# Weight prefetch for the first MoE quad: a second early piece parked in the residual's memory, new ring slot order, first accumulation read from the permuted copy

A Trainium2 kernel in raw Bass, reviewed for correctness before it was run.

## The reference

~~~python
import math
import jax, jax.numpy as jnp
from jax import lax
import numpy as np
D_MODEL = 2048
BATCH = 1
SEQ = 256
DEPTH = 1
CHUNK = 64
D_MIX = D_MODEL
HEAD_DIM = 128
LRU_HEADS = 6
D_LRU = LRU_HEADS * HEAD_DIM
CONV_A = 4
LRU_C = 8.0
CONV_GROUPS = 4
D_CONV = CONV_GROUPS * HEAD_DIM
CONV_B = 3
SB_HEADS = 6
D_SB = SB_HEADS * HEAD_DIM
Q_BLOCK = 128
IN_SPLIT_SIZES = (D_LRU, D_LRU, D_CONV, D_CONV, D_CONV, D_SB, D_SB, D_SB)
D_IN = 2 * D_LRU + 3 * D_CONV + 3 * D_SB
N_GROUPS = 4
EXPERTS_PER_GROUP = 8
N_EXPERTS = N_GROUPS * EXPERTS_PER_GROUP
TOP_K = 2
D_EXPERT = 512
ROW_BLOCK = 128
EPS = 1e-6
kernel_name = 'hymba_style_rglru_shortconv_stickbreak_hiermoe'
def rmsnorm(x, g):
    xf = x.astype(jnp.float32)
    y = xf * lax.rsqrt(jnp.mean(xf * xf, axis=-1, keepdims=True) + EPS)
    return (y * g.astype(jnp.float32)).astype(x.dtype)
def causal_depthwise_conv(x, w):
    k = w.shape[0]
    return lax.conv_general_dilated(x, w[:, None, :].astype(x.dtype), window_strides=(1,),
                                    padding=[(k - 1, 0)],
                                    dimension_numbers=('NWC', 'WIO', 'NWC'),
                                    feature_group_count=x.shape[-1])
def _linear_combine(c1, c2):
    a1, b1 = c1
    a2, b2 = c2
    return a1 * a2, a2 * b1 + b2
def rg_lru(x, w_a, b_a, w_x, b_x, lam):
    bsz, s, _ = x.shape
    xf = x.astype(jnp.float32)
    xh = xf.reshape(bsz, s, LRU_HEADS, HEAD_DIM)
    r = jax.nn.sigmoid(jnp.einsum('bshi,hij->bshj', xh, w_a.astype(jnp.float32)).reshape(bsz, s, D_LRU)
                       + b_a.astype(jnp.float32))
    i = jax.nn.sigmoid(jnp.einsum('bshi,hij->bshj', xh, w_x.astype(jnp.float32)).reshape(bsz, s, D_LRU)
                       + b_x.astype(jnp.float32))
    log_a = -LRU_C * r * jax.nn.softplus(-lam.astype(jnp.float32))
    a = jnp.exp(log_a)
    u = jnp.sqrt(-jnp.expm1(2.0 * log_a)) * (i * xf)
    _, h = lax.associative_scan(_linear_combine, (a, u), axis=1)
    return h.astype(x.dtype)
def stick_breaking_attention(q, k, v):
    s_len = q.shape[2]
    scale = 1.0 / math.sqrt(HEAD_DIM)
    outs = []
    for blk in range(s_len // Q_BLOCK):
        start = blk * Q_BLOCK
        end = start + Q_BLOCK
        qb = q[:, :, start:end]
        kb = k[:, :, :end]
        vb = v[:, :, :end]
        z = jnp.einsum('bhqd,bhkd->bhqk', qb, kb) * scale
        t_pos = start + jnp.arange(Q_BLOCK)[:, None]
        s_pos = jnp.arange(end)[None, :]
        mask = s_pos < t_pos
        log_keep = jnp.where(mask, jax.nn.log_sigmoid(-z), 0.0)
        suffix = lax.cumsum(log_keep, axis=3, reverse=True) - log_keep
        w = jnp.where(mask, jnp.exp(jax.nn.log_sigmoid(z) + suffix), 0.0)
        outs.append(jnp.einsum('bhqk,bhkd->bhqd', w, vb))
    return jnp.concatenate(outs, axis=2)
def hierarchical_moe(h, w_rg, b_rg, w_re, b_re, w_gate, w_up, w_down):
    bsz, s, d = h.shape
    t = bsz * s
    xt = h.reshape(t, d)
    grp_logits = (xt @ w_rg).astype(jnp.float32) + b_rg.astype(jnp.float32)
    grp_prob = jax.nn.softmax(grp_logits, axis=-1)
    g_idx = jnp.argmax(grp_logits, axis=-1)
    p_g = jnp.take_along_axis(grp_prob, g_idx[:, None], axis=-1)[:, 0]
    exp_logits = ((xt @ w_re).astype(jnp.float32) + b_re.astype(jnp.float32)).reshape(t, N_GROUPS, EXPERTS_PER_GROUP)
    in_grp = jnp.take_along_axis(exp_logits, g_idx[:, None, None], axis=1)[:, 0]
    top_p, top_i = lax.top_k(jax.nn.softmax(in_grp, axis=-1), TOP_K)
    top_p = top_p / jnp.sum(top_p, axis=-1, keepdims=True)
    gates = p_g[:, None] * top_p
    expert_ids = g_idx[:, None] * EXPERTS_PER_GROUP + top_i
    tk = t * TOP_K
    flat_e = expert_ids.reshape(tk).astype(jnp.int32)
    flat_g = gates.reshape(tk)
    flat_tok = jnp.repeat(jnp.arange(t, dtype=jnp.int32), TOP_K)
    order = jnp.argsort(flat_e)
    e_sorted = flat_e[order]
    tok_sorted = flat_tok[order]
    g_sorted = flat_g[order]
    counts = jnp.zeros((N_EXPERTS,), jnp.int32).at[flat_e].add(1)
    padded = (counts + ROW_BLOCK - 1) // ROW_BLOCK * ROW_BLOCK
    starts = jnp.cumsum(counts) - counts
    pends = jnp.cumsum(padded)
    pstarts = pends - padded
    dest = pstarts[e_sorted] + (jnp.arange(tk, dtype=jnp.int32) - starts[e_sorted])
    n_blocks = -(-tk // ROW_BLOCK) + N_EXPERTS
    rows = n_blocks * ROW_BLOCK
    x_pad = jnp.zeros((rows, d), xt.dtype).at[dest].set(xt[tok_sorted])
    tok_pad = jnp.full((rows,), t, jnp.int32).at[dest].set(tok_sorted)
    gate_pad = jnp.zeros((rows,), jnp.float32).at[dest].set(g_sorted)
    block_start = jnp.arange(n_blocks, dtype=jnp.int32) * ROW_BLOCK
    block_expert = jnp.minimum(jnp.searchsorted(pends, block_start, side='right'), N_EXPERTS - 1)
    def expert_block(args):
        xb, e = args
        hid = jax.nn.silu(xb @ w_gate[e]) * (xb @ w_up[e])
        return hid @ w_down[e]
    y_pad = lax.map(expert_block, (x_pad.reshape(n_blocks, ROW_BLOCK, d), block_expert))
    y_pad = y_pad.reshape(rows, d) * gate_pad[:, None].astype(y_pad.dtype)
    out = jax.ops.segment_sum(y_pad, tok_pad, num_segments=t + 1)[:t]
    return out.reshape(bsz, s, d)
def setup_inputs(seed: int = 0) -> dict:
    key = jax.random.key(seed)
    ks = jax.random.split(key, 24)
    f32 = jnp.float32
    nrm = lambda k, shape, sc: jax.random.normal(k, shape, f32) * sc
    u = jax.random.uniform(ks[9], (DEPTH, D_LRU), f32, minval=0.9, maxval=0.999)
    sig = u ** (1.0 / LRU_C)
    lam = jnp.log(sig) - jnp.log1p(-sig)
    return {
        'x': jax.random.normal(ks[0], (BATCH, SEQ, D_MODEL), f32),
        'norm_mix': 1.0 + nrm(ks[1], (DEPTH, D_MODEL), 0.1),
        'w_in': nrm(ks[2], (DEPTH, D_MODEL, D_IN), D_MODEL ** -0.5),
        'conv_a_w': nrm(ks[3], (DEPTH, CONV_A, D_LRU), CONV_A ** -0.5),
        'conv_a_b': nrm(ks[4], (DEPTH, D_LRU), 0.02),
        'lru_wa': nrm(ks[5], (DEPTH, LRU_HEADS, HEAD_DIM, HEAD_DIM), HEAD_DIM ** -0.5),
        'lru_ba': nrm(ks[6], (DEPTH, D_LRU), 0.02),
        'lru_wx': nrm(ks[7], (DEPTH, LRU_HEADS, HEAD_DIM, HEAD_DIM), HEAD_DIM ** -0.5),
        'lru_bx': nrm(ks[8], (DEPTH, D_LRU), 0.02),
        'lru_lam': lam,
        'conv_b_w': nrm(ks[10], (DEPTH, CONV_B, D_CONV), CONV_B ** -0.5),
        'q_norm': 1.0 + nrm(ks[11], (DEPTH, HEAD_DIM), 0.1),
        'k_norm': 1.0 + nrm(ks[12], (DEPTH, HEAD_DIM), 0.1),
        'mix_norm': 1.0 + nrm(ks[13], (DEPTH, D_MIX), 0.1),
        'w_out': nrm(ks[14], (DEPTH, D_MIX, D_MODEL), D_MIX ** -0.5),
        'norm_ffn': 1.0 + nrm(ks[15], (DEPTH, D_MODEL), 0.1),
        'w_router_group': nrm(ks[16], (DEPTH, D_MODEL, N_GROUPS), D_MODEL ** -0.5),
        'b_router_group': nrm(ks[17], (DEPTH, N_GROUPS), 0.01),
        'w_router_expert': nrm(ks[18], (DEPTH, D_MODEL, N_EXPERTS), D_MODEL ** -0.5),
        'b_router_expert': nrm(ks[19], (DEPTH, N_EXPERTS), 0.01),
        'w_gate': nrm(ks[20], (DEPTH, N_EXPERTS, D_MODEL, D_EXPERT), D_MODEL ** -0.5),
        'w_up': nrm(ks[21], (DEPTH, N_EXPERTS, D_MODEL, D_EXPERT), D_MODEL ** -0.5),
        'w_down': nrm(ks[22], (DEPTH, N_EXPERTS, D_EXPERT, D_MODEL), D_EXPERT ** -0.5),
    }
def reference(x, norm_mix, w_in, conv_a_w, conv_a_b, lru_wa, lru_ba, lru_wx, lru_bx, lru_lam,
              conv_b_w, q_norm, k_norm, mix_norm, w_out, norm_ffn, w_router_group, b_router_group,
              w_router_expert, b_router_expert, w_gate, w_up, w_down):
    bsz, s, _ = x.shape
    split_idx = [int(c) for c in np.cumsum(IN_SPLIT_SIZES)[:-1]]
    for l in range(DEPTH):
        h = rmsnorm(x, norm_mix[l])
        proj = h @ w_in[l]
        xa, ga, bg, cg, xb, q, k, v = jnp.split(proj, split_idx, axis=-1)
        xa = causal_depthwise_conv(xa, conv_a_w[l]) + conv_a_b[l].astype(xa.dtype)
        ya = rg_lru(xa, lru_wa[l], lru_ba[l], lru_wx[l], lru_bx[l], lru_lam[l]) * jax.nn.gelu(ga)
        yb = bg * causal_depthwise_conv(cg * xb, conv_b_w[l])
        to_heads = lambda z: z.reshape(bsz, s, SB_HEADS, HEAD_DIM).transpose(0, 2, 1, 3).astype(jnp.float32)
        qh = to_heads(rmsnorm(q.reshape(bsz, s, SB_HEADS, HEAD_DIM), q_norm[l]))
        kh = to_heads(rmsnorm(k.reshape(bsz, s, SB_HEADS, HEAD_DIM), k_norm[l]))
        vh = to_heads(v)
        yc = stick_breaking_attention(qh, kh, vh).transpose(0, 2, 1, 3).reshape(bsz, s, D_SB).astype(x.dtype)
        y = jnp.concatenate([ya, yb, yc], axis=-1)
        y = rmsnorm(y.reshape(bsz, s, D_MIX // HEAD_DIM, HEAD_DIM), jnp.ones((HEAD_DIM,), jnp.float32))
        y = y.reshape(bsz, s, D_MIX) * mix_norm[l].astype(y.dtype)
        x = x + y @ w_out[l]
        h2 = rmsnorm(x, norm_ffn[l])
        x = x + hierarchical_moe(h2, w_router_group[l], b_router_group[l], w_router_expert[l],
                                 b_router_expert[l], w_gate[l], w_up[l], w_down[l])
    return x
_drawn_inputs = setup_inputs
def setup_inputs(seed=0):
    import zlib
    import numpy as np
    out = dict(_drawn_inputs(seed))
    spreads = {}
    factors = {'lru_ba': 8.0, 'lru_bx': 8.0, 'b_router_group': 8.0, 'b_router_expert': 4.225}
    for name, (base, spread) in spreads.items():
        noise = np.random.default_rng([zlib.crc32(name.encode()), seed]).standard_normal(out[name].shape)
        drawn = base * np.exp(spread * noise) if base else spread * noise
        out[name] = __import__('jax').numpy.asarray(drawn.astype(out[name].dtype))
    for name, factor in factors.items():
        out[name] = (out[name] * factor).astype(out[name].dtype)
    return out
~~~

## The kernel before

This version passed the check below.

Parts that the change does not touch are left out, as marked.

~~~python
from contextlib import ExitStack
import numpy as np
import concourse.bass as bass
from concourse import mybir
F32 = mybir.dt.float32
F32R = mybir.dt.float32r
BF16 = mybir.dt.bfloat16
I32 = mybir.dt.int32
ALU = mybir.AluOpType
ACT = mybir.ActivationFunctionType
AX = mybir.AxisListType.X
P = 128
EPS = 1e-6
MASKED = -1e30
LRU_C = 8.0
def hymba_layer(nc, x, norm_mix, w_in, conv_a_w, conv_a_b, lru_wa, lru_ba, lru_wx, lru_bx, lru_lam,
                conv_b_w, q_norm, k_norm, mix_norm, w_out, norm_ffn, w_router_group, b_router_group,
                w_router_expert, b_router_expert, w_gate, w_up, w_down, out):
    _, SEQ, D = x.shape
    TILES = SEQ // P
    KC = D // P
    CONV_A, D_LRU = conv_a_w.shape[1:]
    CONV_B, D_CONV = conv_b_w.shape[1:]
    HA, HB = D_LRU // P, D_CONV // P
    HC = (w_in.shape[2] - 2 * D_LRU - 3 * D_CONV) // 3 // P
    NG = w_router_group.shape[2]
    NE = w_router_expert.shape[2]
    EG = NE // NG
    F = w_gate.shape[3]
    FC = F // P
    assert (TILES, KC, FC, HA, HB, HC) == (2, 16, 4, 6, 4, 6)
    PW = 256
    PIECE = KC * PW * 4
    MIX_RING, MOE_RING = 4, 8
    BLK_XA, BLK_GA, BLK_BG = 0, HA, 2 * HA
    BLK_CG, BLK_XB = BLK_BG + HB, BLK_BG + 2 * HB
    BLK_Q = BLK_BG + 3 * HB
    BLK_K, BLK_V = BLK_Q + HC, BLK_Q + 2 * HC
# ... lines 39 to 42 left out
    N_IN = len(order)
    N_OUT = D // PW
    N_MIX = N_IN + N_OUT
    S_XA, S_V, S_GA, S_XB, S_CG, S_BG = 6, 9, 12, 15, 17, 19
    Y_ORDER = (3, 0, 1, 2)
    PARTS = 6
    SLOTS = 32
    QI = 4
    QUADS = NE // QI
    XQ = 4
    NX = XQ * QI
    NI = NE + NX + QI
    H = KC // 2
    DB = D // 4
# ... lines 57 to 63 left out
    with ExitStack() as ctx:
        def sem(name):
            return ctx.enter_context(nc.semaphore(name))
        base = 16512
        def at(name, shape, dt, offset):
            return nc.alloc_sbuf_tensor_at(name, [P] + shape, dt, offset=base + offset)
        o_proj = 6 * PIECE + TILES * D * 4 + 2 * KC * SEQ * 4
        w_split = at("w_split", [4, 4, 2, PW], F32R, 4 * PIECE)
        w_hi, w_lo = w_split[:, :, :, 0, :], w_split[:, :, :, 1, :]
        ring_at = [(i - 1) % MIX_RING * PIECE for i in range(MIX_RING)] + [i * PIECE for i in (4, 5)] + [o_proj + 16 * SEQ * 4 + i * PIECE for i in range(2)]
        ring = [at(f"ring{i}", [KC * PW], F32, ring_at[i]) for i in range(MOE_RING)]
        twin = [at(f"twin{j}", [2 * KC * PW], F32, ring_at[i]) for j, i in enumerate((6, 1, 3, 4))]
        o = 6 * PIECE
        x_acc = at("x_acc", [TILES, D], F32, o)
        conv_a = at("conv_a", [HA, SEQ], F32, o)
        lru_u = at("lru_u", [HA, SEQ], F32, o + HA * SEQ * 4)
        o += TILES * D * 4
        hT = at("hT", [KC, 2, SEQ], F32R, o)
        hT_hi, hT_lo = hT[:, :, 0, :], hT[:, :, 1, :]
        y_parts = at("y_parts", [KC, 2, SEQ], F32R, o)
        y_hi, y_lo = y_parts[:, :, 0, :], y_parts[:, :, 1, :]
        x_exp = at("x_exp", [KC, QI * SLOTS], F32, o)
        o += 8192
        gate_sb = at("gate_sb", [F], F32, o)
        up_sb = at("up_sb", [F], F32, o + 2048)
        silu_sb = at("silu_sb", [FC, SLOTS], F32, o + 4096)
        hidT = at("hidT", [FC, SLOTS], F32, o + 4608)
# ... lines 91 to 94 left out
        o += KC * SEQ * 4 - 8192
        starter = at("starter", [KC * PW], F32, o)
        y_item1 = at("y_item1", [DB], F32, o)
        give1 = at("give1", [TILES, P], F32, o + 2048)
        o += KC * SEQ * 4
        h_tok = at("h_tok", [TILES, D], F32, o)
        squares_x = at("squares_x", [TILES, D], F32, o + TILES * D * 4)
        proj = at("proj", [BLK_V, SEQ], F32, o)
        x2_perm = at("x2_perm", [TILES, KC, P], F32, o)
        lru_w = at("lru_w", [2, HA, P], F32, o + BLK_BG * SEQ * 4)
        lru_a = at("lru_a", [HA, SEQ], F32, o + BLK_BG * SEQ * 4)
# ... lines 106 to 122 left out
        NR = NG + NE
        HALF = P // 2
# ... lines 125 to 145 left out
        squares = at("squares", [TILES, PW], F32, o + 2688)
        y_item0 = at("y_item0", [DB], F32, o + 2688)
        gain_mix = at("gain_mix", [KC], F32, o + 2688 + 2048)
        table_scratch = at("table_scratch", [8], F32, o + 2688 + 2112)
# ... lines 150 to 153 left out
        R_CA, R_CAB = 0, CONV_A * HA
        R_BA, R_BX, R_LAM = R_CAB + HA, R_CAB + 2 * HA, R_CAB + 3 * HA
        R_CB = R_LAM + HA
        R_MIX = R_CB + CONV_B * HB
        R_Q, R_K = R_MIX + KC, R_MIX + KC + 1
        R_FFN = R_K + 1
        R_ALL = R_FFN + KC
# ... lines 161 to 168 left out
        PARS = 16 * len(prm_sources)
        ROUTER_PARS = 16 * 5
        banks = ctx.enter_context(nc.psum_tensor("banks", [P, 8, 512], F32))
        bank = [banks[:, i, :] for i in range(8)]
        AUX = 4
        HEAD_ACT = (D // 2, D // 2 + D // 8)
        b_gate, b_up, b_fold = bank[0], bank[1], bank[2]
        b_down = bank[3]
        b_gath, b_up_fold, b_comb = [bank[4], bank[5]], bank[4], bank[4:8]
        x_in, par_in, router_in = [sem(f"x_in{t}") for t in range(TILES)], sem("par_in"), sem("router_in")
        lru_in, x_again, out_done = sem("lru_in"), sem("x_again"), sem("out_done")
        piece_in = [sem(f"piece_in{i}") for i in range(MOE_RING)]
        starter_in = sem("starter_in")
        consts_ready = sem("consts_ready")
        hi_ready, lo_ready = sem("hi_ready"), sem("lo_ready")
        quarter_used = sem("quarter_used")
        cross_out, proj_free = sem("cross_out"), sem("proj_free")
        aux_full, aux_free = sem("aux_full"), sem("aux_free")
        act_step, dve_step, pool_step = sem("act_step"), sem("dve_step"), sem("pool_step")
        ssq_ready, var_ready, std_ready = sem("ssq_ready"), sem("var_ready"), sem("std_ready")
        gain_in, rstd1_ready = sem("gain_in"), sem("rstd1_ready")
        head_sum, head_std = sem("head_sum"), sem("head_std")
        gain_full, gain_ready, h_late = sem("gain_full"), sem("gain_ready"), sem("h_late")
        head_w = [sem(f"head_w{k}") for k in range(3)]
        h0_ready, h1_ready, hT_full = sem("h0_ready"), sem("h1_ready"), sem("hT_full")
# ... lines 194 to 208 left out
        y_hi_ready = sem("y_hi_ready")
        ssq2_ready = sem("ssq2_ready")
        x2_perm_ready = sem("x2_perm_ready")
        x2T_full, x2T_ready, x2T_used = sem("x2T_full"), sem("x2T_ready"), sem("x2T_used")
        logitsT_full, logitsT_ready = sem("logitsT_full"), sem("logitsT_ready")
        logits_full, e_ready, sub_ready = sem("logits_full"), sem("e_ready"), sem("sub_ready")
        sel_ready, rank_full = sem("sel_ready"), sem("rank_full")
        table_ready = sem("table_ready")
        piece_used = sem("piece_used")
        gate_folded, fold_full, further_done = sem("gate_folded"), sem("fold_full"), sem("further_done")
        gate_out, up_out = sem("gate_out"), sem("up_out")
        silu_ready, hid_ready = sem("silu_ready"), sem("hid_ready")
        y_out_act, y_out_dve = sem("y_out_act"), sem("y_out_dve")
        comb_full, acc_done = sem("comb_full"), sem("acc_done")
        gath_full, gath_out = sem("gath_full"), sem("gath_out")
        chosen_made, pick_ready, pick_gate_ready = sem("chosen_made"), sem("pick_ready"), sem("pick_gate_ready")
        give_full, give_ready = sem("give_full"), sem("give_ready")
        MOE_ORDER = [6, 7] + [(N_MIX + i) % MIX_RING for i in range(MIX_RING)] + [4, 5]
        MIX_USES = [len(range(i, N_MIX, MIX_RING)) for i in range(MIX_RING)] + [0] * 4
        PER_QUAD = PARTS * QI
        assert PER_QUAD % MOE_RING == 0
        STARTER = MOE_RING
        def slot_of(m):
            return m if m <= STARTER else (m - STARTER - 1) % MOE_RING
        def place_of(k, i):
            return MOE_ORDER[slot_of(PARTS * k + i)]
        def begun(m):
            return m == STARTER
        def uses_of(m):
            return len([e for e in range(m + 1) if not begun(e) and slot_of(e) == slot_of(m)])
        def slot_user(s):
            return max(m for m in range(PER_QUAD) if not begun(m) and slot_of(m) == s)
        def twin_of(k, part):
            return (3 * k + part) % (MOE_RING // 2)
        def half_place(q, k, part, h):
            return MOE_ORDER[2 * twin_of(k, part) + h]
        def half_landed(q, k, part, h):
            if h == 1:
                s = 2 * twin_of(k, part) + h
                return 16 * (uses_of(slot_user(s)) + 1 + MIX_USES[half_place(q, k, part, h)])
            return q * (16 * PER_QUAD // MOE_RING) + 16 * ((3 * k + part) // (MOE_RING // 2) + 1
                                                           + MIX_USES[half_place(q, k, part, h)])
        def apart(q, k, part):
            return closing_quad(q) and k == QI - 1 and part >= 1
        def first_piece(k, part, h):
            return PARTS * k + ((part + 2 * h) if part < 2 else 4 + h)
        def half_of(q, k, part, h):
            if first_quad(q):
                m = first_piece(k, part, h)
                return starter[:, :] if begun(m) else ring[MOE_ORDER[slot_of(m)]][:, :]
            if apart(q, k, part):
                return ring[half_place(q, k, part, h)][:, :]
            return twin[twin_of(k, part)][:, h * KC * PW:(h + 1) * KC * PW]
        def half_order(q):
            return [(0, 0), (1, 0), (0, 1), (1, 1)] if first_quad(q) else [(0, 0), (0, 1), (1, 0), (1, 1)]
        def piece_source(i, e):
            if i < 4:
                return (w_gate_p, w_up_p)[i % 2][e][:, (i // 2) * H:(i // 2 + 1) * H, :]
            return w_down_p[e][:, (i - 4) * (FC // 2):(i - 3) * (FC // 2), :]
        def first_quad(q):
            return isinstance(q, int) and q == 0
        def second_quad(q):
            return isinstance(q, int) and q == 1
        def closing_quad(q):
            return isinstance(q, int) and q == QUADS - 1
        U_PRM = 0
        U_QK = 1
        U_Z = U_QK + HC
        U_LRU = U_Z + HC
        U_WT = U_LRU + HA
        U_PV = U_WT + HC
        U_YC = U_PV + HC // 2
        U_YA = U_YC + HC // 2
        U_YB = U_YA + HA // 2
        U_END = U_YB + HB // 2
        def aux(u):
            return bank[AUX + u % 4]
        def main_part(n):
            return banks[:, 2 * (n % 2):2 * (n % 2) + 2, 0:PW]
        def cross_part(n):
            return banks[:, 2 * (n % 2):2 * (n % 2) + 2, PW:2 * PW]
        def proj_place(n):
            if order[n] < BLK_V:
                return proj[:, order[n]:order[n] + 2, :]
            c0 = (order[n] - BLK_V) * P
# ... lines 294 to 296 left out
        Y_RUNS = {3: [(3, 12, 16)], 0: [(5, 0, 4)], 1: [(7, 4, 8)], 2: [(3, 10, 12), (8, 8, 10)]}
        block = ctx.enter_context(nc.Block())
        @block.sync
        def _(sp):
# ... lines 301 to 303 left out
            def parameters():
                sp.wait_ge(consts_ready, 1)
                for r, src in prm_sources:
                    sp.dma_start(prm_rows[r:r + src.shape[0], :], src).then_inc(par_in, 16)
            def router_parameters():
                sp.dma_start(w_rt[:, :, 0:NG], w_router_group[0].rearrange("(c p) g -> p c g", p=P)).then_inc(router_in, 16)
# ... lines 310 to 315 left out
                sp.dma_start(lru_w[:, 1], lru_wx[0].rearrange("h i j -> i h j")).then_inc(lru_in, 16)
            for n in range(N_MIX):
                if n >= MIX_RING:
                    sp.wait_ge(lo_ready, 4 * (n - MIX_RING) + 4)
                dst = ring[n % MIX_RING][:, :].rearrange("p (c n) -> p c n", c=KC)
                if n < N_IN:
                    src = w_in_p[:, :, order[n] * P:order[n] * P + PW]
                else:
                    src = w_out_p[:, :, (n - N_IN) * PW:(n - N_IN + 1) * PW]
                if n == 0:
                    for k in range(4):
                        sp.dma_start(dst[:, 4 * k:4 * k + 4, :], src[:, 4 * k:4 * k + 4, :]).then_inc(
                            head_w[k] if k < 3 else piece_in[0], 16)
                else:
                    sp.dma_start(dst, src).then_inc(piece_in[n % MIX_RING], 16)
                if n == 1:
                    parameters()
                if n == MIX_RING - 1:
                    router_parameters()
                if n == N_IN + 1:
                    sp.wait_ge(lru_out, 1)
                    for t in range(TILES):
                        sp.dma_start(x_acc[:, t, :], x_t[t]).then_inc(x_again, 16)
            def quad(q, n_extra=None):
                def item_pieces(k, e):
                    for i in range(PARTS):
                        m = PARTS * k + i
                        if m < 2:
                            sp.wait_ge(y_split, 4)
                        elif m < 6:
                            sp.wait_ge(lo_ready, 4 * (N_MIX - 6 + m) + 4)
                        elif m == 6:
                            sp.wait_ge(quarter_used, 4 * N_MIX - 2)
                        elif m <= STARTER:
                            sp.wait_ge(quarter_used, 4 * N_MIX)
                        else:
                            sp.wait_ge(piece_used, m - STARTER if m <= STARTER + MOE_RING else m - MOE_RING + 1)
                        src = piece_source(i, e)
                        dst = starter if begun(m) else ring[place_of(k, i)]
                        sp.dma_start(dst[:, :].rearrange("p (c n) -> p c n", n=src.shape[2]),
                                     src).then_inc(starter_in if begun(m) else piece_in[place_of(k, i)], 16)
                def item_twins(k, e):
                    for part, whole in enumerate((w_gate_p, w_up_p, w_down_p)):
                        j = twin_of(k, part)
                        width = F if part < 2 else D
                        if second_quad(q) and 3 * k + part < 4:
                            sp.wait_ge(piece_used, max(slot_user(2 * j), slot_user(2 * j + 1)) + 1)
                        else:
                            sp.wait_ge(piece_used, q * PER_QUAD + 2 * (3 * k + part) - 6)
                        if apart(q, k, part):
                            for h in range(2):
                                place = MOE_ORDER[2 * j + h]
                                sp.dma_start(ring[place][:, :].rearrange("p (c n) -> p c n", n=width),
                                             piece_source((part + 2 * h) if part < 2 else 4 + h, e)).then_inc(
                                                 piece_in[place], 16)
                        else:
                            sp.dma_start(twin[j][:, :].rearrange("p (c n) -> p c n", n=width),
                                         whole[e]).then_inc(piece_in[MOE_ORDER[2 * j]], 16)
                for k in range(QI):
                    if first_quad(q):
                        item_pieces(k, q * QI + k)
                    elif n_extra is None:
                        item_twins(k, q * QI + k)
                    else:
                        with sp.If(n_extra > (q - QUADS) * QI + k):
                            item_twins(k, sp.value_load(tab[0:1, bass.ds((q - QUADS) * QI + (k + 2), 1)],
                                                         min_val=0, max_val=NE - 1))
            quad(0)
            quad(1)
            with sp.Fori(2, QUADS - 1) as q:
                quad(q)
            quad(QUADS - 1)
            sp.wait_ge(table_ready, 1)
            n_extra = sp.value_load(tab[0:1, 0:1], min_val=0, max_val=NX - 1)
# ... lines 390 to 394 left out
            for b in range(8):
                t, n = b // 4, b % 4
                sp.wait_ge(acc_done, (NE - 1) * 8 + (b + 1))
                sp.dma_start(out_t[t][:, n * DB:(n + 1) * DB], x_acc[:, t, n * DB:(n + 1) * DB]).then_inc(out_done, 16)
            sp.wait_ge(out_done, 16 * 8)
        @block.gpsimd
        def _(pool):
# ... lines 402 to 438 left out
            for t in range(TILES):
                pool.wait_ge(rstd1_ready, t + 1)
                for k in range(2, 4):
                    d = slice(k * D // 4, (k + 1) * D // 4)
                    pool.tensor_scalar(h_tok[:, t, d], x_acc[:, t, d], ssq[:, t, 2:3], None,
                                       ALU.mult).then_inc(h_late, 1)
            def square_blocks(dst, src, ready):
                pool.tensor_tensor(dst, src, src, ALU.mult).then_inc(ready, 1)
            for j in range(HC):
                pool.wait_ge(proj_free, j + 1)
# ... lines 449 to 477 left out
            for k in range(N_OUT):
                pool.wait_ge(proj_free, N_IN + k + 1)
                rows = slice(k * PW // KC, (k + 1) * PW // KC)
                for t in range(TILES):
                    ins = pool.tensor_copy(x2_perm[:, t, :, rows].rearrange("p c k -> p k c"),
                                           x_acc[:, t, k * PW:(k + 1) * PW].rearrange("p (k c) -> p k c", c=KC))
                ins.then_inc(x2_perm_ready, 1)
        @block.scalar
        def _(act):
# ... lines 487 to 527 left out
            def split_high(n, quarters=range(4)):
                if 0 in quarters and n > 0:
                    act.wait_ge(piece_in[n % MIX_RING], 16 * (n // MIX_RING + 1))
                for k in quarters:
                    g = 4 * n + k
                    if n == 0:
                        act.wait_ge(head_w[k] if k < 3 else piece_in[0], 16)
                    if g >= 4:
                        act.wait_ge(quarter_used, g - 3)
                    kk = k if n < N_IN else Y_ORDER[k]
                    src = ring[n % MIX_RING][:, kk * 4 * PW:(kk + 1) * 4 * PW].rearrange("p (c n) -> p c n", c=4)
                    act.activation(w_hi[:, k], src, ACT.Copy).then_inc(hi_ready, 1)
            def empty_projection(n):
                act.wait_ge(quarter_used, 4 * n + 4)
# ... lines 542 to 571 left out
            def lru_gates(heads):
                for h in heads:
# ... lines 574 to 577 left out
                    act.activation(lru_u[:, h, :], aux(u)[:, SEQ:2 * SEQ], ACT.Sigmoid,
                                   bias=prm[:, R_BX + h:R_BX + h + 1]).then_inc(aux_free, 1)
            def norm_log(uses, dst):
                for j, u in enumerate(uses):
                    act.wait_ge(aux_full, u + 1)
                    act.activation(dst[:, 2 * j:2 * j + 2, :], aux(u)[:, :].rearrange("p (h k) -> p h k", h=2),
                                   ACT.Ln, scale=1.0 / P, bias=c_eps[:, 0:1]).then_inc(aux_free, 1)
            def norm_exp(uses, dst):
                act.wait_ge(aux_free, uses[-1] + 1)
                for j in range(len(uses)):
# ... lines 588 to 596 left out
            def after_residual(k):
                act.wait_ge(proj_free, N_IN + k + 1)
                if k > 0:
                    act.wait_ge(ssq2_ready, k)
                for t in range(TILES):
                    ins = act.activation(squares[:, t, :], x_acc[:, t, k * PW:(k + 1) * PW], ACT.Square,
                                         accum_out=ssq[:, t, 4 + k:5 + k])
                ins.then_inc(ssq2_ready, 1)
            def transposed_x2(k):
                act.wait_ge(x2T_full, k + 1)
                if k >= 2:
                    act.wait_ge(x2T_used, k - 1)
# ... lines 609 to 706 left out
            def item_step(q, k):
                i = q * QI + k
                begins = first_quad(q) and k == 0
                act.wait_ge(piece_used, i * PARTS + half_order(q).index((0, 1)) + 1)
                if not begins:
                    act.wait_ge(fold_full, i)
# ... lines 713 to 722 left out
                act.activation(give[k % 2][:, :, :], b_fold[:, 2 * P:4 * P].rearrange("p (t s) -> p t s", t=TILES),
                               ACT.Copy).then_inc(give_ready, 1)
                act.wait_ge(piece_used, i * PARTS + 6)
                act.activation(y_item[k % 2][0:P // 2, :], b_down[0:P // 2, :], ACT.Copy).then_inc(y_out_act, 1)
            def quad(q, n_extra=None):
                for k in range(QI):
                    if n_extra is None:
# ... lines 730 to 744 left out
        def _(dve):
# ... lines 746 to 774 left out
            for k in range(2):
                d = slice(k * D // 4, (k + 1) * D // 4)
                dve.tensor_scalar(h_tok[:, 1, d], x_acc[:, 1, d], ssq[:, 1, 2:3], None, ALU.mult).then_inc(h1_ready, 1)
            def hT_low(quarter):
                if quarter == 0:
# ... lines 780 to 801 left out
            def split_low(n, quarters=range(4)):
                for k in quarters:
# ... lines 804 to 808 left out
                    src = ring[n % MIX_RING][:, kk * 4 * PW:(kk + 1) * 4 * PW].rearrange("p (c n) -> p c n", c=4)
                    dve.tensor_tensor(w_lo[:, k], src, w_hi[:, k].bitcast(F32), ALU.subtract).then_inc(lo_ready, 1)
            def add_projection(n):
                dve.wait_ge(cross_out, n + 1)
                dve.tensor_tensor(proj_place(n), proj_place(n), main_part(n), ALU.add).then_inc(proj_free, 1)
            def normalise_qk(pairs):
                for j in pairs:
# ... lines 816 to 821 left out
                    ins.then_inc(qk_ready, 1)
            def causal_conv(dst, src, taps, tap_col, bias_col, heads, dst0, src0):
                for h in heads:
                    d, s = dst[:, dst0 + h, :], src[:, src0 + h, :]
# ... lines 826 to 874 left out
            def residual(k):
# ... lines 876 to 879 left out
                ordered(dve.tensor_tensor(dst, dst, main_part(N_IN + k), ALU.add))
                dve.tensor_tensor(dst, dst, cross_part(N_IN + k), ALU.add).then_inc(proj_free, 1)
            y_, w_ = proj[:, BLK_XA:BLK_XA + HA, :], conv_a[:, :, :]
            for n in range(N_MIX):
# ... lines 884 to 945 left out
            residual(N_OUT - 1)
            dve.wait_ge(ssq2_ready, N_OUT)
            ordered(dve.tensor_reduce(ssq[:, :, 0:1], ssq[:, :, 4:4 + N_OUT], AX, ALU.add))
            dve.tensor_scalar(ssq[:, :, 1:2], ssq[:, :, 0:1], 1.0 / D, EPS, ALU.mult, ALU.add).then_inc(var_ready, 1)
# ... lines 950 to 953 left out
            TT = TILES
# ... lines 955 to 1046 left out
            M = NX + QI
# ... lines 1048 to 1071 left out
            def rank_further_items(t):
# ... lines 1073 to 1078 left out
                ordered(dve.tensor_reduce(gate_item[:, t, NE:NE + M], cr, AX, ALU.add))
            further = [count_further_items, fill_table, lambda: rank_further_items(0), lambda: rank_further_items(1)]
            def gather_out(q):
                for b in range(4):
                    dve.wait_ge(gath_full, q * 4 + (b + 1))
                    if not first_quad(q) and b == 0:
                        dve.wait_ge(piece_used, q * PER_QUAD - 2)
                    dve.tensor_tensor(x_exp[:, 4 * b:4 * b + 4, :],
                                      b_gath[b % 2][:, :].rearrange("p (c s) -> p c s", c=4),
                                      gain_ffn[:, 4 * b:4 * b + 4].unsqueeze(2).to_broadcast([P, 4, P]),
                                      ALU.mult).then_inc(gath_out, 1)
            def accumulate(i, t):
                for n in range(4):
                    dve.wait_ge(comb_full, i * 8 + (4 * t + n + 1))
                    dst = x_acc[:, t, n * DB:(n + 1) * DB]
                    dve.tensor_tensor(dst, dst, b_comb[n][:, :], ALU.add).then_inc(acc_done, 1)
            def item_step(q, k, further_quad=False):
                i = q * QI + k
                begins = first_quad(q) and k == 0
                if not begins and not further_quad:
                    accumulate(i - 1, 0)
                    accumulate(i - 1, 1)
                dve.wait_ge(piece_used, i * PARTS + 4)
                if not begins:
                    dve.wait_ge(fold_full, i)
                dve.tensor_copy(up_sb[:, :].rearrange("p (f k) -> p f k", f=FC),
                                b_up[:, :].rearrange("p (k f) -> p f k", f=FC)).then_inc(up_out, 1)
                dve.wait_ge(silu_ready, i + 1)
                if not begins:
                    dve.wait_ge(piece_used, i * PARTS)
                dve.wait_ge(fold_full, i + 1)
                dve.tensor_tensor(hidT[:, :, :], silu_sb[:, :, :],
                                  b_up_fold[:, 0:P].rearrange("p (f s) -> p f s", f=FC),
                                  ALU.mult).then_inc(hid_ready, 1)
                dve.wait_ge(piece_used, i * PARTS + 6)
                dve.tensor_copy(y_item[k % 2][P // 2:P, :], b_down[P // 2:P, :]).then_inc(y_out_dve, 1)
                if further_quad:
                    accumulate(i, 0)
                    accumulate(i, 1)
            def quad(q, n_extra=None):
                if n_extra is not None:
                    dve.wait_ge(give_full, q * QI)
                    choose(q, q + 1)
                    choose_gates(q)
                gather_out(q)
                if n_extra is None and not closing_quad(q):
                    choose(q + 1, q + 2)
                for k in range(QI):
                    if n_extra is None:
                        item_step(q, k)
                        if first_quad(q):
                            further[k]()
                    else:
                        with dve.If(n_extra > (q - QUADS) * QI + k):
                            item_step(q, k, True)
                if n_extra is None and not closing_quad(q):
                    dve.wait_ge(give_full, (q + 1) * QI)
                    choose_gates(q + 1)
            quad(0)
            with dve.Fori(1, QUADS - 1) as q:
                quad(q)
            quad(QUADS - 1)
            accumulate(NE - 1, 0)
            accumulate(NE - 1, 1)
# ... lines 1143 to 1149 left out
        def _(pe):
# ... lines 1151 to 1174 left out
            def piece(n, parity, kind):
                if not (isinstance(n, int) and n < 2):
                    pe.wait_ge(proj_free, n - 1)
                for k in range(4):
                    if isinstance(n, int) and n == 0 and k < 2:
                        transpose_h(0, k + 2)
                        transpose_h(1, k + 2)
                    pe.wait_ge(lo_ready, n * 4 + (k + 1))
                    if isinstance(n, int) and n == 0:
                        pe.wait_ge(hT_ready, 2 * k + 2)
# ... lines 1185 to 1295 left out
            def transpose_x2(k):
# ... lines 1297 to 1301 left out
                for c in range(2):
                    for t in range(TILES):
                        ins = pe.transpose(bank[AUX + k % 2][:, c * SEQ + t * P:c * SEQ + (t + 1) * P],
                                           x_acc[:, t, (2 * k + c) * P:(2 * k + c + 1) * P], ident[:, :])
                ins.then_inc(x2T_full, 1)
            def logits(k):
                pe.wait_ge(x2T_ready, k + 1)
                for c in range(2):
                    first = (2 * k + c) * NR
                    ins = pe.matmul(logits_bank[HALF * c:HALF * (c + 1), 0:SEQ], w_rt_all[:, first:first + HALF],
                                    x2T[:, k % 2, c, :], start=(k == 0), stop=(k == N_OUT - 1))
                ins.then_inc(x2T_used if k < N_OUT - 1 else logitsT_full, 1)
            pe.wait_ge(router_in, ROUTER_PARS)
            for k in range(N_OUT):
                piece(N_IN + k, (N_IN + k) % 2, "y")
                if k >= 1:
                    transpose_x2(k - 1)
                if k >= 2:
                    logits(k - 2)
            transpose_x2(N_OUT - 1)
            logits(N_OUT - 2)
            logits(N_OUT - 1)
            pe.wait_ge(logitsT_ready, 1)
            for t in range(TILES):
# ... lines 1326 to 1331 left out
            pe.matmul(bank[5][:, NE:2 * NE], ones_b[:, :], sel_b[:, 0, :], start=True, stop=False)
            pe.matmul(bank[5][:, NE:2 * NE], before[:, :], sel_b[:, 1, :], start=False, stop=True)
            pe.matmul(bank[5][:, 2 * NE:3 * NE], ones_b[:, :], sel_b[:, 0, :], start=True, stop=False)
            pe.matmul(bank[5][:, 2 * NE:3 * NE], ones_b[:, :], sel_b[:, 1, :], start=False, stop=True).then_inc(rank_full, 1)
            keep_clock(bank[0], 10)
            def outputs_written(i):
                pe.wait_ge(y_out_act, i)
                pe.wait_ge(y_out_dve, i)
            def landed(q, k, part, h):
                if first_quad(q):
                    m = first_piece(k, part, h)
                    if begun(m):
                        pe.wait_ge(starter_in, 16)
                    else:
                        pe.wait_ge(piece_in[MOE_ORDER[slot_of(m)]], 16 * (uses_of(m) + MIX_USES[MOE_ORDER[slot_of(m)]]))
                elif h == 0 or apart(q, k, part):
                    pe.wait_ge(piece_in[half_place(q, k, part, h)], half_landed(q, k, part, h))
            def combine(i, t, par):
                outputs_written(i + 1)
                pe.wait_ge(give_ready, i + 1)
                for n in range(4):
                    if t == 1:
                        pe.wait_ge(acc_done, i * 8 + n + 1)
                    elif not (isinstance(i, int) and i == 0):
                        pe.wait_ge(acc_done, i * 8 + n - 3)
                    rows = slice(SLOTS * n, SLOTS * (n + 1))
                    pe.matmul(b_comb[n][:, :], give[par][rows, t, :], y_item[par][rows, :],
                              start=True, stop=True).then_inc(comb_full, 1)
            def gather(q, blocks=range(4), further_quad=False):
                if first_quad(q):
                    pe.wait_ge(x2_perm_ready, N_OUT)
                pe.wait_ge(pick_ready, q + 1)
                if not first_quad(q):
                    pe.wait_ge(acc_done, (q * QI - (0 if further_quad else 1)) * 8)
                for b in blocks:
                    if not (first_quad(q) and b < 2):
                        pe.wait_ge(gath_out, q * 4 + (b - 1))
                    for c in range(4):
                        for t in range(TILES):
                            ins = pe.matmul(b_gath[b % 2][:, c * P:(c + 1) * P], x2_perm[:, t, 4 * b + c, :],
                                            pick[:, t].rearrange("p i s -> p (i s)"), start=(t == 0), stop=(t == 1))
                    ins.then_inc(gath_full, 1)
            def item_step(q, k, further_quad=False):
                i = q * QI + k
                begins = first_quad(q) and k == 0
                ends = closing_quad(q) and k == QI - 1
                defers = not begins and not further_quad
# ... lines 1379 to 1385 left out
                for step, (part, h) in enumerate(half_order(q)):
# ... lines 1387 to 1393 left out
                    for cc in range(H):
# ... lines 1395 to 1398 left out
                        ins = pe.matmul(dst[SLOTS * j:SLOTS * (j + 1), :], x_exp[:, c, cols],
                                        weights[:, cc * F:(cc + 1) * F], start=(c < 4), stop=(c >= KC - 4))
                    ins.then_inc(piece_used, 1)
                    if step == 0 and defers:
                        if k == 0:
# ... lines 1404 to 1420 left out
                if defers:
                    pe.wait_ge(acc_done, i * 8 - 3)
                elif further_quad:
                    pe.wait_ge(acc_done, i * 8)
                if k == 0:
                    pe.wait_ge(gath_out, q * 4 + 4)
# ... lines 1427 to 1432 left out
                for h in range(2):
# ... lines 1434 to 1437 left out
                    for ff in range(FC // 2):
                        f = h * (FC // 2) + ff
                        for n in range(4):
                            ins = pe.matmul(b_down[SLOTS * n:SLOTS * (n + 1), :], hidT[:, f, :],
                                            weights[:, ff * D + n * DB:ff * D + (n + 1) * DB],
                                            start=(f == 0), stop=(f == FC - 1))
                    ins.then_inc(piece_used, 1)
                if further_quad:
                    combine(i, 0, k % 2)
                    combine(i, 1, k % 2)
            def quad(q, n_extra=None):
                if first_quad(q):
                    gather(q, range(2))
# ... lines 1451 to 1470 left out
_INS = ['x', 'norm_mix', 'w_in', 'conv_a_w', 'conv_a_b', 'lru_wa', 'lru_ba', 'lru_wx', 'lru_bx', 'lru_lam',
        'conv_b_w', 'q_norm', 'k_norm', 'mix_norm', 'w_out', 'norm_ffn', 'w_router_group', 'b_router_group',
        'w_router_expert', 'b_router_expert', 'w_gate', 'w_up', 'w_down']
def kernel(**inputs):
# ... lines 1475 to 1478 left out
    for name in _INS:
        a = np.ascontiguousarray(inputs[name])
        arrays[f"in_{name}"] = a
        args.append(nc.dram_tensor(f"in_{name}", a.shape, mybir.dt.from_np(a.dtype), kind="ExternalInput").ap())
    args.append(nc.dram_tensor("out_0", inputs["x"].shape, F32, kind="ExternalOutput").ap())
# ... lines 1484 to 1487 left out
~~~

## The change

The change gets one more weight piece on chip before the first expert starts. Once the residual has been copied, transposed and squared, the bytes of `x_acc` stand idle until the first accumulation, so the last down half of item 0 (`LODGER`) is loaded there. The first accumulation then takes the residual from `x2_perm` and writes fresh sums into `x_acc`. The slot, twin and semaphore arithmetic is shifted to match, and the DVE's further-item bookkeeping moves into the time when the PE computes the down projection.

~~~diff
--- before.py
+++ after.py
@@ -74,8 +74,9 @@
         ring = [at(f"ring{i}", [KC * PW], F32, ring_at[i]) for i in range(MOE_RING)]
         twin = [at(f"twin{j}", [2 * KC * PW], F32, ring_at[i]) for j, i in enumerate((6, 1, 3, 4))]
         o = 6 * PIECE
         x_acc = at("x_acc", [TILES, D], F32, o)
+        lodger = at("lodger", [KC * PW], F32, o)
         conv_a = at("conv_a", [HA, SEQ], F32, o)
         lru_u = at("lru_u", [HA, SEQ], F32, o + HA * SEQ * 4)
         o += TILES * D * 4
         hT = at("hT", [KC, 2, SEQ], F32R, o)
@@ -177,9 +178,9 @@
         b_gath, b_up_fold, b_comb = [bank[4], bank[5]], bank[4], bank[4:8]
         x_in, par_in, router_in = [sem(f"x_in{t}") for t in range(TILES)], sem("par_in"), sem("router_in")
         lru_in, x_again, out_done = sem("lru_in"), sem("x_again"), sem("out_done")
         piece_in = [sem(f"piece_in{i}") for i in range(MOE_RING)]
-        starter_in = sem("starter_in")
+        starter_in, lodger_in = sem("starter_in"), sem("lodger_in")
         consts_ready = sem("consts_ready")
         hi_ready, lo_ready = sem("hi_ready"), sem("lo_ready")
         quarter_used = sem("quarter_used")
         cross_out, proj_free = sem("cross_out"), sem("proj_free")
@@ -226,37 +227,41 @@
         MOE_ORDER = [6, 7] + [(N_MIX + i) % MIX_RING for i in range(MIX_RING)] + [4, 5]
         MIX_USES = [len(range(i, N_MIX, MIX_RING)) for i in range(MIX_RING)] + [0] * 4
         PER_QUAD = PARTS * QI
         assert PER_QUAD % MOE_RING == 0
-        STARTER = MOE_RING
+        LODGER, STARTER = PARTS - 1, MOE_RING + 1
+        AHEAD = [m for m in range(MOE_RING + 2) if m != LODGER] + [LODGER]
         def slot_of(m):
-            return m if m <= STARTER else (m - STARTER - 1) % MOE_RING
+            return AHEAD.index(m) if m < MOE_RING + 2 else (m - MOE_RING - 2) % MOE_RING
         def place_of(k, i):
             return MOE_ORDER[slot_of(PARTS * k + i)]
         def begun(m):
-            return m == STARTER
+            return m in (LODGER, STARTER)
         def uses_of(m):
             return len([e for e in range(m + 1) if not begun(e) and slot_of(e) == slot_of(m)])
         def slot_user(s):
             return max(m for m in range(PER_QUAD) if not begun(m) and slot_of(m) == s)
         def twin_of(k, part):
-            return (3 * k + part) % (MOE_RING // 2)
+            return (3 * k + part + MOE_RING // 2 - 1) % (MOE_RING // 2)
         def half_place(q, k, part, h):
             return MOE_ORDER[2 * twin_of(k, part) + h]
         def half_landed(q, k, part, h):
             if h == 1:
                 s = 2 * twin_of(k, part) + h
                 return 16 * (uses_of(slot_user(s)) + 1 + MIX_USES[half_place(q, k, part, h)])
-            return q * (16 * PER_QUAD // MOE_RING) + 16 * ((3 * k + part) // (MOE_RING // 2) + 1
-                                                           + MIX_USES[half_place(q, k, part, h)])
+            first_uses = uses_of(slot_user(2 * twin_of(k, part)))
+            return (q - 1) * (16 * PER_QUAD // MOE_RING) + 16 * ((3 * k + part) // (MOE_RING // 2) + 1 + first_uses
+                                                                 + MIX_USES[half_place(q, k, part, h)])
         def apart(q, k, part):
             return closing_quad(q) and k == QI - 1 and part >= 1
         def first_piece(k, part, h):
             return PARTS * k + ((part + 2 * h) if part < 2 else 4 + h)
         def half_of(q, k, part, h):
             if first_quad(q):
                 m = first_piece(k, part, h)
-                return starter[:, :] if begun(m) else ring[MOE_ORDER[slot_of(m)]][:, :]
+                if begun(m):
+                    return (starter if m == STARTER else lodger)[:, :]
+                return ring[MOE_ORDER[slot_of(m)]][:, :]
             if apart(q, k, part):
                 return ring[half_place(q, k, part, h)][:, :]
             return twin[twin_of(k, part)][:, h * KC * PW:(h + 1) * KC * PW]
         def half_order(q):
@@ -336,25 +341,34 @@
                     sp.wait_ge(lru_out, 1)
                     for t in range(TILES):
                         sp.dma_start(x_acc[:, t, :], x_t[t]).then_inc(x_again, 16)
             def quad(q, n_extra=None):
-                def item_pieces(k, e):
-                    for i in range(PARTS):
-                        m = PARTS * k + i
-                        if m < 2:
+                def first_pieces(order):
+                    for m in order:
+                        k, i = m // PARTS, m % PARTS
+                        if slot_of(m) < 2 and m < MOE_RING:
                             sp.wait_ge(y_split, 4)
-                        elif m < 6:
-                            sp.wait_ge(lo_ready, 4 * (N_MIX - 6 + m) + 4)
-                        elif m == 6:
+                        elif m < PARTS + 1 and m != LODGER:
+                            sp.wait_ge(lo_ready, 4 * (N_MIX - 6 + slot_of(m)) + 4)
+                        elif m == PARTS + 1:
                             sp.wait_ge(quarter_used, 4 * N_MIX - 2)
-                        elif m <= STARTER:
+                        elif m in (MOE_RING, STARTER):
                             sp.wait_ge(quarter_used, 4 * N_MIX)
+                        elif m == LODGER:
+                            sp.wait_ge(x2_perm_ready, N_OUT)
+                            sp.wait_ge(x2T_full, N_OUT)
+                            sp.wait_ge(ssq2_ready, N_OUT)
                         else:
-                            sp.wait_ge(piece_used, m - STARTER if m <= STARTER + MOE_RING else m - MOE_RING + 1)
-                        src = piece_source(i, e)
-                        dst = starter if begun(m) else ring[place_of(k, i)]
+                            sp.wait_ge(piece_used, max(e for e in range(m) if not begun(e) and slot_of(e) == slot_of(m)) + 1)
+                        src = piece_source(i, k)
+                        if m == LODGER:
+                            dst, landed_in = lodger, lodger_in
+                        elif m == STARTER:
+                            dst, landed_in = starter, starter_in
+                        else:
+                            dst, landed_in = ring[place_of(k, i)], piece_in[place_of(k, i)]
                         sp.dma_start(dst[:, :].rearrange("p (c n) -> p c n", n=src.shape[2]),
-                                     src).then_inc(starter_in if begun(m) else piece_in[place_of(k, i)], 16)
+                                     src).then_inc(landed_in, 16)
                 def item_twins(k, e):
                     for part, whole in enumerate((w_gate_p, w_up_p, w_down_p)):
                         j = twin_of(k, part)
                         width = F if part < 2 else D
@@ -370,12 +384,13 @@
                                                  piece_in[place], 16)
                         else:
                             sp.dma_start(twin[j][:, :].rearrange("p (c n) -> p c n", n=width),
                                          whole[e]).then_inc(piece_in[MOE_ORDER[2 * j]], 16)
+                if first_quad(q):
+                    first_pieces(AHEAD + list(range(MOE_RING + 2, PER_QUAD)))
+                    return
                 for k in range(QI):
-                    if first_quad(q):
-                        item_pieces(k, q * QI + k)
-                    elif n_extra is None:
+                    if n_extra is None:
                         item_twins(k, q * QI + k)
                     else:
                         with sp.If(n_extra > (q - QUADS) * QI + k):
                             item_twins(k, sp.value_load(tab[0:1, bass.ds((q - QUADS) * QI + (k + 2), 1)],
@@ -1090,9 +1105,19 @@
             def accumulate(i, t):
                 for n in range(4):
                     dve.wait_ge(comb_full, i * 8 + (4 * t + n + 1))
                     dst = x_acc[:, t, n * DB:(n + 1) * DB]
-                    dve.tensor_tensor(dst, dst, b_comb[n][:, :], ALU.add).then_inc(acc_done, 1)
+                    if isinstance(i, int) and i == 0:
+                        if t == 0 and n == 0:
+                            dve.wait_ge(x2_perm_ready, N_OUT)
+                            dve.wait_ge(piece_used, LODGER + 1)
+                        rows = slice(n * DB // KC, (n + 1) * DB // KC)
+                        ins = dve.tensor_tensor(dst.rearrange("p (k c) -> p k c", c=KC),
+                                                x2_perm[:, t, :, rows].rearrange("p c k -> p k c"),
+                                                b_comb[n][:, :].rearrange("p (k c) -> p k c", c=KC), ALU.add)
+                    else:
+                        ins = dve.tensor_tensor(dst, dst, b_comb[n][:, :], ALU.add)
+                    ins.then_inc(acc_done, 1)
             def item_step(q, k, further_quad=False):
                 i = q * QI + k
                 begins = first_quad(q) and k == 0
                 if not begins and not further_quad:
@@ -1109,8 +1134,10 @@
                 dve.wait_ge(fold_full, i + 1)
                 dve.tensor_tensor(hidT[:, :, :], silu_sb[:, :, :],
                                   b_up_fold[:, 0:P].rearrange("p (f s) -> p f s", f=FC),
                                   ALU.mult).then_inc(hid_ready, 1)
+                if first_quad(q):
+                    further[k]()
                 dve.wait_ge(piece_used, i * PARTS + 6)
                 dve.tensor_copy(y_item[k % 2][P // 2:P, :], b_down[P // 2:P, :]).then_inc(y_out_dve, 1)
                 if further_quad:
                     accumulate(i, 0)
@@ -1125,10 +1152,8 @@
                     choose(q + 1, q + 2)
                 for k in range(QI):
                     if n_extra is None:
                         item_step(q, k)
-                        if first_quad(q):
-                            further[k]()
                     else:
                         with dve.If(n_extra > (q - QUADS) * QI + k):
                             item_step(q, k, True)
                 if n_extra is None and not closing_quad(q):
@@ -1340,9 +1365,9 @@
             def landed(q, k, part, h):
                 if first_quad(q):
                     m = first_piece(k, part, h)
                     if begun(m):
-                        pe.wait_ge(starter_in, 16)
+                        pe.wait_ge(starter_in if m == STARTER else lodger_in, 16)
                     else:
                         pe.wait_ge(piece_in[MOE_ORDER[slot_of(m)]], 16 * (uses_of(m) + MIX_USES[MOE_ORDER[slot_of(m)]]))
                 elif h == 0 or apart(q, k, part):
                     pe.wait_ge(piece_in[half_place(q, k, part, h)], half_landed(q, k, part, h))
~~~

## The check

The check is the build for the chip, then a run in the instruction-level simulator with its race detector on. The run must end, and the outputs must be finite and agree with the reference within bounds. The ways it can end:

A. it passes
B. a data race: two accesses to the same memory (SBUF, PSUM or DRAM) that nothing orders, a PSUM bank conflict among them
C. a semaphore race: a wait that different increments can meet, or an increment or clear that is not ordered with a wait and can change what the wait sees
D. deadlock or hang: instructions wait on each other for ever, whether the build finds the cycle, the simulator stops, or the run times out
E. NaN or inf turns up in an output or on the way
F. wrong values: finite, but they differ from the reference by more than the check allows
G. a read of memory that was never written or still holds another tile's data, or an access out of bounds
H. the build refuses the kernel: no space, an operand or instruction that the hardware rules do not allow, or a check of the builder such as low-precision accumulation
I. the chip stops the program with an error

## The review, before the run

**Lodger against the residual (highest risk).** `lodger` is `KC * PW * 4` = 16384 bytes, exactly `TILES * D * 4`, at `x_acc`'s offset.
- The visible readers of the finished residual are Pool's copy, the PE transposes and ACT's squares. The load waits for all three: `x2_perm_ready, N_OUT`, `x2T_full, N_OUT` and `ssq2_ready, N_OUT`. Each semaphore has one incrementing engine and reaches 8. The DVE residual writes precede them through `proj_free`.
- The PE reads the lodger after `lodger_in` reaches 16.
- The DVE overwrites it only after `piece_used, LODGER + 1` = 6, which is the down half with m = 5.
- All eight (t, n) blocks of `x_acc` are written by `accumulate(0, …)`, so no weight bytes survive into the sum.

**Layout of the first accumulation.** Pool stores element d = 16k + c at `x2_perm[:, t, c, k]`. For block n, `rows` is 32n to 32n+32, and the view `p c k -> p k c` is [128, 32, 16]. The destination and the PSUM operand, split as `(k c)`, have the same shape and order. Only one operand is in PSUM. Gathers need `x2_perm` in every quad, so it stays intact. `i` is a Python int at this call.

**Slots.** `AHEAD` = 0,1,2,3,4,6,7,8,9,5.
- Ring slots 0–7 first hold m = 0,1,2,3,4,6,7,8. From m = 10 on, the slot is (m−10)%8.
- The waits for m = 2,3,4,6 are `lo_ready` of mix pieces 25–28, at places 1,2,3,0, which match `MOE_ORDER`.
- m = 7 takes the first half of `w_split` after 114 quarters; m = 8 takes the second after 116.
- Reuse waits run 1,2,3,4,5,7,8,9 for m = 10–17 and 11–16 for m = 18–23. Each is the previous occupant plus one.
- Every early piece, m = 5 included, is issued before the queue first waits on `piece_used`, so there is no cycle.

**Twins.** The last first-quad users of slots 0–7 are 18,19,20,21,22,23,16,17. The rotated `twin_of` visits twins 3,0,1,2 and waits for 18,20,22,24. With s = 3k + part, later waits `24q + 2s − 6` still name the use four parts earlier, because 12 parts per quad is a multiple of four.

**Landing counts.** Even slots 0,2,4 have three first-quad uses and slot 6 has two. `first_uses` plus `(q - 1) * 48` gives the right totals. Part 0 of quad 1 on place 4 waits for 48, its third load. In the closing quad, part 1 on place 1 waits for 7+3+18+3 loads, and odd places 2 and 0 wait for 11 and 12. All agree with the DMAs issued.

**Starter (least trust).** `STARTER` is now m = 9, item 1's second up half, and `give1` and `y_item1` lie inside its bytes.
- `y_item1` waits for `piece_used` 12, so it is safe.
- ACT enters item 1 at `piece_used` 9, while the starter is read until 10. The `give1` write is therefore safe only if something between orders it after the second up half.
- ACT's gate copy, fold and SiLU should precede that write. A gate fold issued by the PE after its four-step loop gives the ordering. In the first quad the gate finishes at step 2, so folding before step 3 would stall the PE. The fold's lines are not shown, so this is inference.

**Moved bookkeeping.** `further[k]()` now runs before `y_out_dve`. It would hang only if it waited on PE work behind combine, and its visible tail is plain DVE reduction. Scratch that aliased `hidT` would now race, but nothing visible suggests that.

**Other points.** The additions are the same fp32 additions. One extra semaphore is used. `keep_clock` could read `x_acc`, but a constant operand is far likelier.

Chances: A 82, B 10, C 1, D 3, E 0.5, F 2, G 0.5, H 1, I 0.
Forecast: A.

## The result

The version failed with a data race.

~~~text
RaceCondition: Single-core race (core 0)
WRITE(give1_79) without proper synchronization with prior op READ(starter_77) which is PE instruction #2217, but this WRITE is only synchronized with PE instructions through #2215.
Prior Instruction I-5707 :  PE Matmult out=[dt.float32@banks_set+131584:[[4096, 32], [1, 512]]] in=[dt.float32@starter_77_set+512:[[4096, 128], [1, 512]], dt.float32@x_exp_68_set+1184:[[2048, 128], [1, 32]]] start_tensor_calc=False stop_tensor_calc=False tile_size=(128, 32) tile_position=(0, 32) 
Current Instruction I-1291 : ACT Activation wait:S[give_full]>=2 out=[dt.float32@give1_79_set:[[256, 128], [1, 256]]] in=[dt.float32@banks_set+1280:[[4096, 128], [1, 256]], 0, 1, 0] func=ActivationFunctionType.Copy  update:S[give_ready]++1
~~~

## The repair

A later version passed the same check. Against the failing version:

~~~diff
--- before.py
+++ after.py
@@ -222,20 +222,20 @@
         y_out_act, y_out_dve = sem("y_out_act"), sem("y_out_dve")
         comb_full, acc_done = sem("comb_full"), sem("acc_done")
         gath_full, gath_out = sem("gath_full"), sem("gath_out")
         chosen_made, pick_ready, pick_gate_ready = sem("chosen_made"), sem("pick_ready"), sem("pick_gate_ready")
         give_full, give_ready = sem("give_full"), sem("give_ready")
         MOE_ORDER = [6, 7] + [(N_MIX + i) % MIX_RING for i in range(MIX_RING)] + [4, 5]
         MIX_USES = [len(range(i, N_MIX, MIX_RING)) for i in range(MIX_RING)] + [0] * 4
         PER_QUAD = PARTS * QI
         assert PER_QUAD % MOE_RING == 0
-        LODGER, STARTER = PARTS - 1, MOE_RING + 1
-        AHEAD = [m for m in range(MOE_RING + 2) if m != LODGER] + [LODGER]
+        LODGER, STARTER = PARTS - 1, MOE_RING
+        AHEAD = [m for m in range(MOE_RING + 2) if m not in (LODGER, STARTER)] + [STARTER, LODGER]
         def slot_of(m):
             return AHEAD.index(m) if m < MOE_RING + 2 else (m - MOE_RING - 2) % MOE_RING
         def place_of(k, i):
             return MOE_ORDER[slot_of(PARTS * k + i)]
         def begun(m):
             return m in (LODGER, STARTER)
         def uses_of(m):
             return len([e for e in range(m + 1) if not begun(e) and slot_of(e) == slot_of(m)])
         def slot_user(s):
@@ -345,19 +345,19 @@
                 def first_pieces(order):
                     for m in order:
                         k, i = m // PARTS, m % PARTS
                         if slot_of(m) < 2 and m < MOE_RING:
                             sp.wait_ge(y_split, 4)
                         elif m < PARTS + 1 and m != LODGER:
                             sp.wait_ge(lo_ready, 4 * (N_MIX - 6 + slot_of(m)) + 4)
                         elif m == PARTS + 1:
                             sp.wait_ge(quarter_used, 4 * N_MIX - 2)
-                        elif m in (MOE_RING, STARTER):
+                        elif m in (MOE_RING + 1, STARTER):
                             sp.wait_ge(quarter_used, 4 * N_MIX)
                         elif m == LODGER:
                             sp.wait_ge(x2_perm_ready, N_OUT)
                             sp.wait_ge(x2T_full, N_OUT)
                             sp.wait_ge(ssq2_ready, N_OUT)
                         else:
                             sp.wait_ge(piece_used, max(e for e in range(m) if not begun(e) and slot_of(e) == slot_of(m)) + 1)
                         src = piece_source(i, k)
                         if m == LODGER:
~~~

## Which parts matter

Each of these was run through the same check:

- only the part of the repair at lines 231 to 232 (from `LODGER, STARTER = PARTS - 1, MOE_RING + 1`) of the failing version: was refused by the build ("ValueError: max() iterable argument is empty /   line 304, in hymba_layer: @block.sync /   line 398, in _: quad(0)")
- only the part of the repair at lines 354 to 354 (from `elif m in (MOE_RING, STARTER):`) of the failing version: was refused by the build ("ValueError: max() iterable argument is empty /   line 304, in hymba_layer: @block.sync /   line 398, in _: quad(0)")

## Why

**The fault.** `starter`, `y_item1` and `give1` share memory. `starter` begins at offset `o`, and `give1` begins at `o + 2048` bytes, so `give1` covers fp32 elements 512 to 767 of `starter`. The line that opened the fault is `LODGER, STARTER = PARTS - 1, MOE_RING + 1`. It moves the starter from piece 8 to piece 9.

In the first quad, `half_order` is `(0, 0), (1, 0), (0, 1), (1, 1)`. For item 1 these are pieces 6, 7, 8 and 9. Piece 8 is the second gate half, and finishing it brings `piece_used` to 9. Piece 9 is the second up half, and finishing it brings `piece_used` to 10.

On ACT, item 1 opens with `act.wait_ge(piece_used, i * PARTS + half_order(q).index((0, 1)) + 1)`, which is 6 + 2 + 1 = 9. In the old version the starter was piece 8, so this same wait also proved that the PE had finished with `starter` before ACT wrote `give1`. After the change the last read of `starter` ends at 10, and this wait was left at 9.

**The message, decoded.** The PE read can be placed from its operands.
- `starter_77_set+512` is `cc * F` with `cc` = 1 and F = 512.
- `x_exp_68_set+1184` is 9 · 128 + 32, that is chunk c = 9 and the columns of k = 1. This is the second half of item 1.
- `banks_set+131584` is 32 · 4096 + 512, that is partition 32 of bank 1, which is `b_up`.

So the read is the second matmul of item 1's second up half. Elements 512 to 1023 contain all of `give1`. The matmul with `cc` = 0 reads only elements 0 to 511, where `y_item1` lies, so it does not meet `give1`.

The write is ACT's copy into `give[k % 2]`, under `S[give_full]>=2`. Neither that wait nor any wait before it on ACT orders it after a PE instruction later than #2215. The read is #2217.

**The repair.** `LODGER, STARTER = PARTS - 1, MOE_RING` makes piece 8 the starter again. `AHEAD` becomes 0, 1, 2, 3, 4, 6, 7, 9, 8, 5, so piece 9 takes ring slot 7, and the starter is still loaded just before the lodger. The last read of `starter` again ends at `piece_used` 9, which ACT already awaits before it writes `give1`. This removes the race itself. It restores a true order and does not merely quiet the detector.

The edit to `elif m in (MOE_RING + 1, STARTER):` does not touch the order against `give1`. It is bookkeeping that the new numbering needs. Without it, piece 9 falls into the `else` branch, where slot 7 has no earlier ring user, and `max()` is empty. With that edit alone, `STARTER` is still 9, so the tuple holds 9 twice and piece 8 falls into the same branch. Both parts alone were refused with `max() iterable argument is empty`, so neither stands without the other.

The lodger in `x_acc`, the accumulation from `x2_perm`, the rotation of `twin_of` and the moved `further[k]()` stay as they were in the version that passed. None of them had to change for the race to go, though the lodger is the reason that the pieces were renumbered.

**Not settled.** The PE lines that raise `give_full` and fold the gate are left out, so what #2215 does is not shown. That it directly precedes the up half is likely but inferred. Whether the starter's own load could also have landed on top of `give1` was not reported and not run. An ACT wait for `piece_used` 10 before item 1's `give1` copy would close the reported pair too; not run.

## On a chip

It could do harm: if ACT's copy landed before the PE read those bytes, item 1's up product would be computed with `give1` values in place of weights, and the output would be wrong without an error. The page "Trainium Architecture — The Big Picture" states that engines run independently and that unsynchronised access to the same memory is a real hazard. How often the order would go wrong on silicon is not shown.

## The review in hindsight

The review found the right bytes and the right numbers: "ACT enters item 1 at `piece_used` 9, while the starter is read until 10." It named this as the place of least trust, then gave B 10 and forecast A.

The step that went wrong is "A gate fold issued by the PE after its four-step loop gives the ordering." That fold's place was assumed, together with the view that folding earlier "would stall the PE". The message refutes the ordering: ACT's write reached only PE #2215, before the read. The review did mark it as inference.

What was printed pointed the other way. In the version that passed, `STARTER` was `MOE_RING` = 8, and ACT's wait of 9 was exactly `STARTER + 1`. The change moved the starter to 9, left the ACT wait alone, and added no wait for 10 before the `give1` copy. A visible order had been lost, and only an unseen line could replace it. That called for a much larger chance on B.

Nothing in the runs contradicts the checks of the lodger, the `x2_perm` layout, the slots and the landing counts. The repair left the lodger and the layout untouched and passed; it did give ring slot 7 to piece 9 in place of piece 8, so the review's slot list describes the failing version.

## What to carry to other kernels

When a change gives a shared buffer to a different user, list every other tensor at those addresses and recompute, for each one's writer, the semaphore value that proves the new last read is over. A wait written for another purpose may have been guarding the memory by an exact match of numbers, and moving the user by one step breaks it although no wait line changes. If the only remaining order rests on an assumed instruction position, count it as missing. Renumbering must also reach every branch that lists the special cases: here either half of the repair alone was refused by the build.
